# A change to a kernel

A Trainium2 kernel in Tile. Each change is traced through the code before it is run; then its result is given, and at the end why.

## The inputs

From the reference program:

~~~python
D_MODEL = 1024
BATCH = 1
SEQ = 512
DEPTH = 1
GRID_W = 64
CTX_LEN = 256
N_MIXERS = 4
EPS = 1e-6
N_MOD = 6
FNET_GROUPS = 4
FNET_GROUP_DIM = D_MODEL // FNET_GROUPS
NA_HEADS = 16
NA_HEAD_DIM = D_MODEL // NA_HEADS
NA_WIN_ROWS = 8
NA_WIN_COLS = 16
SG_CHUNK = 128
SG_GROUPS = 4
SG_DIM = D_MODEL
SG_GROUP_DIM = SG_DIM // SG_GROUPS
ATT_HEADS = 16
ATT_KV_HEADS = 4
ATT_GROUP = ATT_HEADS // ATT_KV_HEADS
ATT_HEAD_DIM = D_MODEL // ATT_HEADS
ATT_Q_BLOCK = 128
ROPE_THETA = 10000.0
FFN_DIM = 2816
FFN_CONV = 3
MIX_WIDTH = D_MODEL
RWKV_WIDTH = MIX_WIDTH // 2
POOL_WIDTH = MIX_WIDTH - RWKV_WIDTH
HEAD_SIZE = 64
N_HEADS = RWKV_WIDTH // HEAD_SIZE
D_DECAY_LORA = max(32, int(round(1.8 * RWKV_WIDTH ** 0.5 / 32)) * 32)
D_AAA_LORA = max(32, int(round(1.8 * RWKV_WIDTH ** 0.5 / 32)) * 32)
D_GATE_LORA = max(32, int(round(0.6 * RWKV_WIDTH ** 0.8 / 32)) * 32)
POOL_WINDOWS = (2, 4, 8, 16)
N_POOL_GROUPS = len(POOL_WINDOWS)
RWKV_COLS = sum(SPLIT_SIZES[:6])
def setup_inputs(seed=0):
    out = dict(first_inputs(seed))
    for name, value in second_inputs(seed + 1).items():
        if name != "x":
            out[name + "_2"] = value
    return out
def setup_inputs(seed=0):
    import zlib
    import numpy as np
    out = dict(_drawn_inputs(seed))
    spreads = {}
    factors = {'b_mod': 4.217,
     'g_norm_mix': 8.0,
     'g_norm_ffn': 7.515,
     'b_ffn_conv': 38.191,
     'w_lora_up_2': 7.835,
     'a0_2': 4.908,
     'ln_b_2': 8.0,
     'k_k_2': 3.08}
    for name, (base, spread) in spreads.items():
        noise = np.random.default_rng([zlib.crc32(name.encode()), seed]).standard_normal(out[name].shape)
        drawn = base * np.exp(spread * noise) if base else spread * noise
        out[name] = jnp.asarray(drawn.astype(out[name].dtype))
    for name, factor in factors.items():
        out[name] = (out[name] * factor).astype(out[name].dtype)
    return out
~~~

## The kernel

This version passes the check below. Parts that the changes do not touch are left out, as marked.

~~~python
import math
import numpy as np
import concourse.bass as bass
import concourse.tile as tile
from concourse import mybir
F32 = mybir.dt.float32
F32R = mybir.dt.float32r
F16 = mybir.dt.float16
AF = mybir.ActivationFunctionType
ALU = mybir.AluOpType
MULT, ADD, SUB = ALU.mult, ALU.add, ALU.subtract
P = 128
S = 512
D = 1024
KD = D // P
FF = 2816
NF = FF // P
THIRDS = ((0, 8), (8, 15), (15, 22))
NPAIR = 4
NCH = S // P
C0 = math.exp(-0.5)
FSCALE = 1.0 / math.sqrt(512.0 * 256.0)
_VEC = [
    ("c", 8), ("b_mod", 48), ("g_mix", 8), ("g_ffn", 8), ("cw0", 22), ("cw1", 22), ("cw2", 22), ("cb", 22),
    ("g_final", 8), ("n1", 8), ("nm", 8), ("n2", 8), ("nf", 8),
    ("mu_g0", 1), ("mu_g1", 1), ("mu_r", 4), ("mu_k", 4), ("mu_v", 4),
    ("w0", 4), ("a0", 4), ("k_k", 4), ("k_a", 4), ("r_k", 4), ("ln_w", 4), ("ln_b", 4), ("pool_scale", 4),
    ("eps", 1), ("gneps", 1), ("sgn", 1),
]
_OFF = {}
_n = 0
for _name, _w in _VEC:
    _OFF[_name] = (_n, _w)
    _n += _w
NV = _n
def _cols(v):
    return np.ascontiguousarray(np.reshape(v, (-1, P)).T)
def _blocks(w):
    k, m = w.shape
    return np.ascontiguousarray(w.reshape(k // P, P, m // P, P).transpose(2, 1, 0, 3)).reshape(m // P, P, k)
def _consts():
# ... lines 42 to 56 left out
    cnt = np.zeros((P, 64))
    for gi, win in enumerate((2, 4, 8, 16)):
        cnt[:, gi * 16:(gi + 1) * 16] = 1.0 / np.minimum(np.arange(1, 17), win)
    c32 = np.concatenate([ident, blk, strict, incl, cnt], axis=1).astype(f)
# ... lines 61 to 68 left out
_VP = np.concatenate([np.r_[j * P + 64:j * P + P, j * P:j * P + 64] for j in range(NPAIR)])
def _layout(inp):
# ... lines 71 to 80 left out
    def glu(g, u):
        return np.ascontiguousarray(np.stack([_blocks(g), _blocks(u)], axis=1))
    up = a["w_ffn_up"][0]
    out["gu0"] = glu(up[:, :FF], up[:, FF:])
    out["dn0"] = _blocks(a["w_ffn_down"][0])
    out["gu1"] = glu(a["ffn1_w_gate_2"][0], a["ffn1_w_up_2"][0])
    out["dn1"] = _blocks(a["ffn1_w_down_2"][0])
    out["gu2"] = glu(a["ffn2_w_gate_2"][0], a["ffn2_w_up_2"][0])
    out["dn2"] = _blocks(a["ffn2_w_down_2"][0])
    out["fnet"] = _blocks(a["w_fnet_out"][0])
    wo = a["w_out_2"][0]
# ... lines 92 to 107 left out
    vec = np.zeros((P, NV), f)
    def put(name, v):
        o, n = _OFF[name]
        vec[:, o:o + n] = _cols(v)
    put("c", a["c"][0])
    put("b_mod", a["b_mod"][0][mp])
    put("g_mix", a["g_norm_mix"][0])
    put("g_ffn", a["g_norm_ffn"][0])
    for t in range(3):
        put("cw%d" % t, a["w_ffn_conv"][0, t])
    put("cb", a["b_ffn_conv"][0])
    put("g_final", a["g_final"])
    put("n1", a["ffn1_norm_2"][0])
    put("nm", a["mix_norm_2"][0])
    put("n2", a["ffn2_norm_2"][0])
    put("nf", a["final_norm_2"])
    mu = a["mu_shift_2"][0]
    z = np.zeros(64, f)
    put("mu_g0", np.concatenate([mu[1536:1600], z]))
    put("mu_g1", np.concatenate([mu[1600:1696], z[:32]]))
    put("mu_r", mu[0:512])
    put("mu_k", mu[512:1024])
    put("mu_v", mu[1024:1536][_VP])
    for n in ("w0", "a0", "k_k", "k_a", "r_k", "pool_scale"):
        put(n, a[n + "_2"][0].reshape(-1))
    for n in ("ln_w", "ln_b"):
        put(n, a[n + "_2"][0][_VP])
    put("eps", np.full(P, 1e-6, f))
    put("gneps", np.full(P, 64e-5, f))
    sg = np.ones(P, f)
    sg[0] = -1.0
    put("sgn", sg)
    out["vec"] = vec
    out["lmat"], out["c32"], out["c16"] = _consts()
    return out
def _build(nc, tc, A, outT, tap=None):
    PSUM = bass.MemoryType.PSUM
    V, SC, G, PE = nc.vector, nc.scalar, nc.gpsimd, nc.tensor
    if tap is None:
        def tap(name, ap):
            pass
    def tt(out, a, b, op, eng=V):
        eng.tensor_tensor(out=out, in0=a, in1=b, op=op)
    def stt(out, a, s, b, op0, op1):
        V.scalar_tensor_tensor(out=out, in0=a, scalar=s, in1=b, op0=op0, op1=op1)
    def act(out, a, func, scale=1.0, bias=0.0):
        SC.activation(out=out, in_=a, func=func, scale=scale, bias=bias)
    def pool(name, bufs=1, space=None):
        cm = tc.tile_pool(name=name, bufs=bufs) if space is None else tc.tile_pool(name=name, bufs=bufs, space=space)
        return cm, cm.__enter__()
    pp_cm, pp = pool("pp")
    wp_cm, wp = pool("wp", 3)
    vec = pp.tile([P, NV], F32, name="vec")
    nc.sync.dma_start(out=vec, in_=A["vec"])
    def vc(name, j=0, n=1):
        o, w = _OFF[name]
        return vec[:, o + j:o + j + n]
    h = [pp.tile([P, S], F32, name=f"h{k}") for k in range(KD)]
    xh = [pp.tile([P, S], F32R, name=f"xh{k}") for k in range(KD)]
    xl = [pp.tile([P, S], F32R, name=f"xl{k}") for k in range(KD)]
    ones = pp.tile([P, P], F32, name="ones")
    V.memset(ones, 1.0)
    R1 = pp.tile([P, S], F32, name="R1")
    st_acc = pp.tile([P, S], F32, name="st_acc")
    st_last = pp.tile([P, S], F32, name="st_last")
    def wsplit(raw, n):
        wh = wp.tile([P, 1024], F32R, tag="wh", name="wh")
        SC.copy(wh[:, :n], raw[:, :n])
        wl = wp.tile([P, 1024], F32R, tag="wl", name="wl")
        tt(wl[:, :n], raw[:, :n], wh[:, :n].bitcast(F32), SUB)
        return wh, wl
    def wload(ap, n):
        raw = wp.tile([P, 1024], F32, tag="raw", name="raw")
        nc.sync.dma_start(out=raw[:, :n], in_=ap)
        return wsplit(raw, n)
    def gemm(ps, w, ks, rh, rl, first, last, k0=0):
        wh, wl = w
        n = len(ks)
        for i, k in enumerate(ks):
            cs = slice((k0 + i) * P, (k0 + i + 1) * P)
            f, l = first and i == 0, last and i == n - 1
            PE.matmul(ps, wh[:, cs], rh[k], start=f, stop=False)
            PE.matmul(ps, wh[:, cs], rl[k], start=False, stop=False)
            PE.matmul(ps, wl[:, cs], rh[k], start=False, stop=l)
    def split(k, src, scale):
        act(xh[k], src, AF.Copy, scale=scale)
        stt(xl[k], src, scale, xh[k].bitcast(F32), MULT, SUB)
    class Stat:
        def __init__(self, pool, name, acc=None, last=None, n=S, bufs=2, tag="st_sq"):
            self.pool, self.name, self.i, self.n, self.bufs, self.tag = pool, name, 0, n, bufs, tag
            self.acc = pool.tile([P, n], F32, name=name + "_acc") if acc is None else acc
            self.last = pool.tile([P, n], F32, name=name + "_last") if last is None else last
        def add(self, src, scale=1.0):
            if self.i == 0:
                act(self.acc, src, AF.Square, scale=scale)
            elif self.i == KD - 1:
                act(self.last, src, AF.Square, scale=scale)
            else:
                sq = self.pool.tile([P, self.n], F32, tag=self.tag, name="sq", bufs=self.bufs)
                act(sq, src, AF.Square, scale=scale)
                tt(self.acc, self.acc, sq, ADD, eng=G)
            self.i += 1
        def sums(self, ps):
            PE.matmul(ps, ones, self.acc, start=True, stop=False)
            PE.matmul(ps, ones, self.last, start=False, stop=True)
            return ps
    def rstd(ps, out, scale=1.0 / D):
        act(out, ps, AF.Sqrt, scale=scale, bias=vc("eps"))
        V.reciprocal(out=out, in_=out)
    cact = pp.tile([P, 8], F32, name="cact")
    act(cact, vc("c", 0, 8), AF.Silu)
    warm = pp.tile([P, 1], F32, name="warm")
    act(warm, vc("eps"), AF.Sqrt)
    def mod_steps(ci, out, on_pool, accp, rawt, tmpt, bank):
        acc = accp.tile([P, D], F32, tag="macc", name=f"macc{ci}", bufs=2 if ci < 5 else 1)
        for k in range(KD):
            raw = rawt()
            nc.sync.dma_start(out=raw, in_=A["w_mod"][ci, k])
            if k == 0:
                act(acc, raw, AF.Copy, scale=cact[:, 0:1])
            elif on_pool:
                t = tmpt()
                act(t, raw, AF.Copy, scale=cact[:, k:k + 1])
                tt(acc, acc, t, ADD, eng=G)
            else:
                stt(acc, raw, cact[:, k:k + 1], acc, MULT, ADD)
            yield
        for hh in range(2):
            pm = bank("pm").rearrange("p (j n) -> p j n", j=4)
            for j in range(4):
                cs = slice((hh * 4 + j) * P, (hh * 4 + j + 1) * P)
                PE.matmul(pm[:, j, 0:96], acc[:, cs], ones[:, 0:96], start=True, stop=True)
            tt(out[:, hh * 4:hh * 4 + 4], pm[:, :, 0], vc("b_mod", ci * 8 + hh * 4, 4), ADD)
        yield
    def run(gen):
        for _ in gen:
            pass
    dp_cm, dp = pool("dp")
    dh = [dp.tile([P, S], F32R, name=f"dh{k}") for k in range(KD)]
    dl_ = [dp.tile([P, S], F32R, name=f"dl{k}") for k in range(KD)]
    modt = [pp.tile([P, 8], F32, name=f"mod{i}") for i in range(6)]
    gt1, sc2, sh2, gt2 = modt[2:]
    gs2 = pp.tile([P, 8], F32, name="gs2")
    ps_cm, psp = pool("ps0", 1, PSUM)
    def mmb(name="mm"):
        return psp.tile([P, S], F32, tag="mm", name=name, bufs=7)
    def auxb(name="aux"):
        return psp.tile([P, S], F32, tag="aux", name=name, bufs=1)
    sp_cm, sp = pool("sp")
    xab = [sp.tile([P, D], F32, name=f"xab{i}") for i in range(4)]
    for i in (0, 2, 1, 3):
        nc.sync.dma_start(out=xab[i], in_=A["xab"][i])
    lm = sp.tile([P, 2, 1024], F32, name="lm")
    for i in range(2):
        nc.sync.dma_start(out=lm[:, i, :], in_=A["lmat"][i])
    ssq = sp.tile([P, 4], F32, name="ssq")
    rs = sp.tile([P, 4], F32, name="rs")
    rsg = sp.tile([P, 1], F32, name="rsg")
    xe = [sp.tile([P, D], F32, name=f"xe{i}") for i in range(2)]
    xeo = sp.tile([P, D], F32, name="xeo")
    xo = [xab[0], xab[1]]
    def tbt():
        return sp.tile([P, D], F32, tag="tb", name="tb", bufs=2)
    for i in range(2):
        for q in (i, 2 + i):
            junk = tbt()
            SC.activation(out=junk, in_=xab[q], func=AF.Square, accum_out=ssq[:, q:q + 1])
        act(rs[:, i:4:2], ssq[:, i:4:2], AF.Sqrt, scale=1.0 / D, bias=vc("eps"))
        V.reciprocal(out=rs[:, i:4:2], in_=rs[:, i:4:2])
# ... lines 277 to 279 left out
        if i == 0:
# ... lines 281 to 283 left out
            stt(xeo, xab[0], rs[:, 0:1], tb2, MULT, ADD)
        stt(xo[i], xab[i], rs[:, i:i + 1], tb, MULT, SUB)
    gs1 = sp.tile([P, 8], F32, name="gs1")
    cnt_raw = [0]
    def rawt():
        cnt_raw[0] += 1
        if cnt_raw[0] <= 16 and cnt_raw[0] % 5 in (0, 2, 4):
            return wp.tile([P, D], F32, tag="raw", name="mraw")
        return sp.tile([P, D], F32, tag="mraw", name="mraw", bufs=2)
    def mod_in(ci, on_pool):
        rt = (lambda: sp.tile([P, D], F32, tag="mrawp", name="mraw", bufs=2)) if on_pool else rawt
        return mod_steps(ci, modt[ci], on_pool, sp, rt, tbt, auxb)
    def mod_half(ci):
        run(mod_in(ci, False))
        stt(gs1[:, 4 * ci:4 * ci + 4], modt[ci][:, 0:4], 1.0, vc("g_mix", 4 * ci, 4), ADD, MULT)
    def ldft(ct):
        cs = slice(ct * P, (ct + 1) * P)
        ps = mmb("zps")
        for (a, b, l0) in ((0, 129, xe[0]), (129, 257, xeo)):
            PE.matmul(ps[:, a:b], l0[:, cs], lm[:, 0, a:b], start=True, stop=False)
            PE.matmul(ps[:, a:b], xe[1][:, cs], lm[:, 1, a:b], start=False, stop=True)
        PE.matmul(ps[:, 257:512], xo[0][:, cs], lm[:, 0, 257:512], start=True, stop=False)
        PE.matmul(ps[:, 257:512], xo[1][:, cs], lm[:, 1, 257:512], start=False, stop=True)
        return ps
    def zevac(ct, ps):
        z = sp.tile([P, S], F32, tag="Z", name="Z", bufs=4)
        act(z, ps, AF.Copy, scale=gs1[:, ct:ct + 1])
        stt(z[:, 0:1], modt[ct // 4][:, 4 + ct % 4:5 + ct % 4], 512.0 * FSCALE, z[:, 0:1], MULT, ADD)
        return z
    def ddft(ct, Z):
        t = ct % 2
        ps = mmb("gps")
        for u in range(2):
            PE.matmul(ps[:, 0:257], lm[:, u, 512 + t * P:512 + (t + 1) * P], Z[u][:, 0:257], start=u == 0, stop=u == 1)
# ... lines 318 to 320 left out
        gsn = sp.tile([P, 255], F32, tag="gsn", name="gsn", bufs=2)
        SC.copy(gsn, ps[:, 257:512])
        F = sp.tile([P, S], F32, tag="F", name="F", bufs=1)
        tt(F[:, 2:256:2], ps[:, 1:128], gsn[:, 0:127], SUB)
        tt(F[:, 510:256:-2], ps[:, 1:128], gsn[:, 0:127], ADD)
        tt(F[:, 1:256:2], ps[:, 129:257], gsn[:, 127:255], SUB)
        tt(F[:, 511:256:-2], ps[:, 129:257], gsn[:, 127:255], ADD)
        V.tensor_copy(F[:, 0:257:256], ps[:, 0:129:128])
        SC.copy(xh[ct], F)
        tt(xl[ct], F, xh[ct].bitcast(F32), SUB)
        tap(f"F{ct}", F)
    for hf in range(2):
        lps = [ldft(4 * hf + c) for c in range(4)]
        mod_half(hf)
        for g in (2 * hf, 2 * hf + 1):
            Z = [zevac(2 * g + t, lps[2 * (g % 2) + t]) for t in range(2)]
            for t in range(2):
                ddft(2 * g + t, Z)
    def later_pool():
        yield from mod_in(4, True)
    def later_dve():
        yield from mod_in(2, False)
        yield from mod_in(3, False)
        stt(gs2, sc2, 1.0, vc("g_ffn", 0, 8), ADD, MULT)
        yield
    lat = [later_pool(), later_dve()]
    def adv(*n):
        for g, c in zip(lat, n):
            for _ in range(c):
                next(g, None)
    for k in range(4):
        nc.sync.dma_start(out=h[k], in_=A["xT"][k])
    adv(0, 2)
    st = Stat(sp, "s1", st_acc, st_last, bufs=1)
    fps = []
    def fevac(m):
        stt(h[m], fps[m], gt1[:, m:m + 1], h[m], MULT, ADD)
        st.add(h[m])
    for m in range(KD):
        w = wload(A["fnet"][m], 1024)
        if m < 4:
            nc.sync.dma_start(out=h[m + 4], in_=A["xT"][m + 4])
        ps = mmb("fps")
        gemm(ps, w, range(KD), xh, xl, True, True)
        adv(1, 2)
        fps.append(ps)
        if m >= 4:
            fevac(m - 4)
    for m in range(4, KD):
        fevac(m)
    adv(99, 99)
    for m in range(KD):
        act(dh[m], h[m], AF.Copy, scale=gs2[:, m:m + 1])
        stt(dl_[m], h[m], gs2[:, m:m + 1], dh[m].bitcast(F32), MULT, SUB)
    sp_cm.__exit__(None, None, None)
    fp_cm, fp = pool("f0")
    Ra = fp.tile([P, S], F32, name="Ra")
    Rb = fp.tile([P, S], F32, name="Rb")
    def zmake():
        rstd(st.sums(auxb("s1")), Ra)
        for k in range(KD):
            zz = fp.tile([P, S], F32, tag="cv", name="zz", bufs=2)
            tt(zz, h[k], Ra, MULT)
            z2 = fp.tile([P, S], F32, tag="sl", name="z2", bufs=2)
            act(z2, zz, AF.Identity, scale=gs2[:, k:k + 1], bias=sh2[:, k:k + 1])
            SC.copy(xh[k], z2)
            tt(xl[k], z2, xh[k].bitcast(F32), SUB)
            tap(f"z{k}", z2)
    def ffn(fp, mmb, gu, dn, hidden, down_scale, post, late, first=None, halves=False):
        ring = {}
        def put(f, hm):
            hh = fp.tile([P, S], F32R, tag="hmh", name="hmh", bufs=11)
            SC.copy(hh, hm)
            hl = fp.tile([P, S], F32R, tag="hml", name="hml", bufs=11)
            tt(hl, hm, hh.bitcast(F32), SUB)
            ring[f] = (hh, hl)
        def emit_up(f):
            ws = [wload(A[gu][f, i], 1024) for i in range(2)]
            pss = [mmb(f"up{i}") for i in range(2)]
            if f == 0:
                for k in range(KD):
                    for i in range(2):
                        gemm(pss[i], ws[i], [k], xh, xl, k == 0, k == KD - 1, k0=k)
                late()
            else:
                for i in range(2):
                    gemm(pss[i], ws[i], range(KD), xh, xl, True, True)
            put(f, hidden(f, pss[0], pss[1]))
        nxt = 0 if first is None else first(put)
        for ti, (a, b) in enumerate(THIRDS):
            for f in range(nxt, min(b + 1, NF)):
                emit_up(f)
            nxt = min(b + 1, NF)
            lastt = ti == len(THIRDS) - 1
            for hv in range(2 if lastt and halves else 1):
                tok = slice(256 * hv, 256 * hv + 256) if lastt and halves else slice(0, S)
                rh = {f: ring[f][0][:, tok] for f in range(a, b)}
                rl = {f: ring[f][1][:, tok] for f in range(a, b)}
                for m in range(KD):
                    w = wload(A[dn][m, :, a * P:b * P], (b - a) * P)
                    ps = mmb("dps")[:, 0:tok.stop - tok.start]
                    gemm(ps, w, range(a, b), rh, rl, True, True)
                    stt(h[m][:, tok], ps, down_scale(m), h[m][:, tok], MULT, ADD)
                    if lastt:
                        post(m, tok)
    def conv_hidden(f, pg, pu):
        t = fp.tile([P, S], F32, tag="cv", name="cv", bufs=2)
        act(t, pg, AF.Identity, scale=vc("cw1", f), bias=vc("cb", f))
        stt(t[:, 1:S], pg[:, 0:S - 1], vc("cw0", f), t[:, 1:S], MULT, ADD)
        stt(t[:, 0:S - 1], pg[:, 1:S], vc("cw2", f), t[:, 0:S - 1], MULT, ADD)
        s = fp.tile([P, S], F32, tag="sl", name="sl", bufs=2)
        act(s, t, AF.Silu)
        hm = fp.tile([P, S], F32, tag="hm", name="hm", bufs=2)
        tt(hm, s, pu, MULT)
        next(mod5, None)
        return hm
    mod5 = mod_steps(5, gt2, False, fp, lambda: wp.tile([P, D], F32, tag="raw", name="mraw"), None, auxb)
    def first0(put):
        s2 = fp.tile([P, KD, 2], F32R, name="s2hl")
        SC.copy(s2[:, :, 0], sh2)
        tt(s2[:, :, 1], sh2, s2[:, :, 0].bitcast(F32), SUB)
        bsb = fp.tile([P, 4], F32, name="bsb")
        pss = {}
        bps = mmb("bps")
        for f in range(2):
            for i in range(2):
                w = wload(A["gu0"][f, i], 1024)
                j = 2 * f + i
                ps = pss[j] = mmb(f"fu{i}")
                gemm(ps, w, range(KD), dh, dl_, True, True)
                if j == 0:
                    zmake()
                for k in range(KD):
                    cs = slice(k * P, (k + 1) * P)
                    PE.matmul(bps[:, 4 * j:4 * j + 2], w[0][:, cs], s2[:, k, :], start=k == 0, stop=False)
                    PE.matmul(bps[:, 4 * j:4 * j + 2], w[1][:, cs], s2[:, k, :], start=False, stop=k == KD - 1)
        bv = bps[:, 0:16].rearrange("p (j n) -> p j n", n=4)
        b0 = fp.tile([P, 4], F32, name="b0")
        SC.copy(b0, bv[:, :, 0])
        tt(bsb, bv[:, :, 1], b0, ADD)
        for f in range(2):
            vv = []
            for i in range(2):
                t = fp.tile([P, S], F32, tag="uu", name="du", bufs=2)
                tt(t, pss[2 * f + i], Ra, MULT)
                act(t, t, AF.Identity, bias=bsb[:, 2 * f + i:2 * f + i + 1])
                vv.append(t)
            put(f, conv_hidden(f, vv[0], vv[1]))
        return 2
    gfn = fp.tile([P, 8], F32, name="gfn")
    tt(gfn, vc("g_final", 0, 8), vc("n1", 0, 8), MULT)
    sa, sb = Stat(fp, "s2a", st_acc, st_last), Stat(fp, "s2b")
    def post0(m, tok):
        split(m, h[m], gfn[:, m:m + 1])
        sa.add(h[m])
        sb.add(h[m], scale=vc("g_final", m))
    ffn(fp, mmb, "gu0", "dn0", conv_hidden, lambda m: gt2[:, m:m + 1], post0, None, first=first0)
    def late1():
        rstd(sa.sums(auxb("s2a")), Ra)
        tt(R1, Ra, Ra, MULT)
        tt(Rb, sb.sums(auxb("s2b")), R1, MULT)
        rstd(Rb, Rb)
        tt(R1, Ra, Rb, MULT)
        for k in range(KD):
            stt(h[k], h[k], vc("g_final", k), Ra, MULT, MULT)
            tap(f"x2_{k}", h[k])
    def glu_hidden(fp):
        def hidden(f, pg, pu):
            t = fp.tile([P, S], F32, tag="cv", name="cv", bufs=2)
            tt(t, pg, R1, MULT)
            s = fp.tile([P, S], F32, tag="sl", name="sl", bufs=2)
            act(s, t, AF.Silu)
            u = fp.tile([P, S], F32, tag="uu", name="uu", bufs=2)
            tt(u, pu, R1, MULT)
            hm = fp.tile([P, S], F32, tag="hm", name="hm", bufs=2)
            tt(hm, s, u, MULT, eng=G)
            return hm
        return hidden
    s3 = Stat(fp, "s3", st_acc, st_last)
    def post1(m, tok):
        split(m, h[m], vc("nm", m))
        s3.add(h[m])
        tap(f"x3_{m}", h[m])
    ffn(fp, mmb, "gu1", "dn1", glu_hidden(fp), lambda m: 0.5, post1, late1)
    fp_cm.__exit__(None, None, None)
    ps_cm.__exit__(None, None, None)
    dp_cm.__exit__(None, None, None)
    dr_cm = tc.tile_pool(name="dr", bufs=1, space=bass.MemoryType.DRAM)
    dr = dr_cm.__enter__()
    hres = [dr.tile([P, S], F32, name=f"hres{k}") for k in range(KD)]
    for k in range(KD):
        nc.gpsimd.dma_start(out=hres[k], in_=h[k])
    with tc.tile_pool(name="rk", bufs=1) as rk, tc.tile_pool(name="ps3", bufs=1, space=PSUM) as psp:
        c32 = rk.tile([P, 576], F32, name="c32")
        nc.gpsimd.dma_start(out=c32, in_=A["c32"])
        c16 = rk.tile([P, 1024], F16, name="c16")
        nc.gpsimd.dma_start(out=c16, in_=A["c16"])
        sm = rk.tile([P, 1536], F32, name="sm")
        nc.gpsimd.dma_start(out=sm, in_=A["small"])
# ... lines 520 to 523 left out
        om = rk.tile([P, 14], F32, name="om")
        o = _OFF["mu_g0"][0]
        V.tensor_scalar(out=om, in0=vec[:, o:o + 14], scalar1=-1.0, scalar2=1.0, op0=MULT, op1=ADD)
        nrk = rk.tile([P, 4], F32, name="nrk")
        V.tensor_scalar(out=nrk, in0=vc("r_k", 0, 4), scalar1=-1.0, scalar2=None, op0=MULT)
        omka = rk.tile([P, 4], F32, name="omka")
        V.tensor_scalar(out=omka, in0=vc("k_a", 0, 4), scalar1=-1.0, scalar2=1.0, op0=MULT, op1=ADD)
        Sb = [None] + [rk.tile([P, P], F32, name=f"S{i}") for i in (1, 2, 3)]
        for t in Sb[1:]:
            G.memset(t, 0.0)
        phis = [rk.tile([P, 2, P], F32, name="phi")]
        for t in phis:
            G.memset(t, 0.0)
        def T(tag, n=S, dt=F32, bufs=1):
            return rk.tile([P, n], dt, tag=tag, name=tag, bufs=bufs)
        def T4(tag, dt=F32, bufs=1):
            return rk.tile([P, NCH, P], dt, tag=tag, name=tag, bufs=bufs)
        def bank(tag):
            return psp.tile([P, S], F32, tag=tag, name=tag, bufs={"pj": 2, "mm": 4, "qq": 2}[tag])
        def ch(t):
            return t.rearrange("p (c n) -> p c n", c=NCH)
        def bc(m):
            return m.unsqueeze(1).to_broadcast([P, NCH, P])
        def mm4(ps, lhs, rhs):
            for c in range(NCH):
                PE.matmul(ps[:, c * P:(c + 1) * P], lhs(c), rhs(c), start=True, stop=True)
        def proj(mt):
            w = wload(A["win"][mt], 1024)
            ps = bank("pj")
            for k in range(KD):
                gemm(ps, w, [k], xh, xl, k == 0, k == KD - 1, k0=k)
                if k % 2:
                    yield
            return ps
        def shifted(mt, mi, tag, bufs=1):
# ... lines 559 to 570 left out
        def lora(base, rhs, j, tag):
            ps = bank(tag)
            PE.matmul(ps, sm[:, base + j * P:base + (j + 1) * P], rhs, start=True, stop=True)
            return ps
        R2 = rk.tile([P, S], F32, name="R2")
        L = {}
        prep, mid = {}, {}
        ys = [None] * 8
        def p_stage(j):
            if j == 0:
                L["g0"] = yield from shifted(0, 0, "g0")
                L["th"] = T("th")
                act(L["th"], L["g0"], AF.Tanh)
                L["sgm"] = yield from shifted(1, 1, "sgm")
                act(L["sgm"], L["sgm"], AF.Sigmoid)
            ps = lora(0, L["th"], j, "qq")
            sg = T("sg")
            act(sg, ps, AF.Sigmoid, bias=vc("w0", j))
# ... lines 589 to 593 left out
            for c in range(NCH):
                cs = slice(c * P, (c + 1) * P)
                V.tensor_tensor_scan(out=cum[:, cs], data0=ones, data1=sg[:, cs], initial=0.0, op0=MULT, op1=ADD)
            dl = T("dl", 528)[:, 0:516].rearrange("p (c n) -> p c n", c=NCH)
            cumc = ch(cum)
            tt(dl[:, :, 1:129], cumc, cumc[:, :, 63:64].to_broadcast([P, NCH, P]), SUB)
            V.tensor_scalar(out=dl[:, :, 0:1], in0=cumc[:, :, 63:64], scalar1=-1.0, scalar2=None, op0=MULT)
            gm = rk.tile([P, 4], F32, tag="gm", name="gm", bufs=2)
            tt(gm[:, 0:3], dl[:, 0:3, 128], cumc[:, 1:4, 63], ADD)
            act(gm[:, 0:3], gm[:, 0:3], AF.Exp, scale=-C0)
            em = rk.tile([P, NCH, P], F32, tag="sg", name="em")
            act(em, dl[:, :, 1:129], AF.Exp, scale=C0)
            ep = dl
            act(ep, dl, AF.Exp, scale=-C0)
            yield
            k = yield from shifted(2 + 3 * j, 6 + j, "k")
# ... lines 610 to 619 left out
            be = T("be")
            tt(be, kk, a, MULT, eng=G)
            tt(ch(be), ch(be), em, MULT, eng=G)
            kf = T("kf", bufs=2)
            act(kf, a, AF.Identity, scale=vc("k_a", j), bias=omka[:, j:j + 1])
            tt(kf, kf, k, MULT)
            ka = T("ka")
            tt(ch(ka), ch(kf), em, MULT, eng=G)
            al = kk
            tt(ch(al), ch(kk), ep[:, :, 0:128], MULT)
# ... lines 630 to 633 left out
            rkf = kf
            tt(rkf, r, kf, MULT, eng=G)
            yield
            v = yield from shifted(4 + 3 * j, 10 + j, "v", bufs=2)
            prep[j] = dict(al=al, be=be, ka=ka, rho=rho, rkf=rkf, v=v, gm=gm)
        def m_stage(j):
            d = prep[j]
            al, be, ka, rho, v, gm = d["al"], d["be"], d["ka"], d["rho"], d["v"], d["gm"]
            AR = rk.tile([P, NCH, 2, 2, P], F32, tag="AR", name="AR")
            for hh in range(2):
                q, z = slice(64 * hh, 64 * hh + 64), slice(64 - 64 * hh, 128 - 64 * hh)
                G.memset(AR[z, :, hh], 0.0)
                SC.copy(AR[q, :, hh, 0, :], ch(al)[q])
                SC.copy(AR[q, :, hh, 1, :], ch(rho)[q])
            AQ = rk.tile([P, NCH, 2, 2, P], F32, tag="AQ", name="AQ")
            BQ = rk.tile([P, NCH, 2, 2, P], F32, tag="BQ", name="BQ")
# ... lines 650 to 658 left out
            for hh in range(2):
# ... lines 660 to 662 left out
                tt(TT[hh], TT[hh], bc(id16), ADD)
                tt(AQ[:, :, hh, 0, :], AQ[:, :, hh, 0, :], bc(ident), ADD, eng=G)
            for hh in range(2):
                ps = bank("mm")
                mm4(ps, lambda c: TT[hh][:, c, :], lambda c: id16)
                Tm[hh] = T4(f"Tm{hh}", F16)
                SC.copy(Tm[hh], ch(ps))
            yield
            rh = [T4(f"rh{hh}") for hh in range(2)]
            vt, bt, kt = T("vt"), T("bt"), T("kt")
            def tokm(src, dst):
                ps = bank("mm")
                for c in range(NCH):
                    PE.transpose(ps[:, c * P:(c + 1) * P], src[:, c * P:(c + 1) * P], ident)
                if dst is not None:
                    SC.copy(dst, ps)
                else:
                    for hh in range(2):
                        q = slice(64 * hh, 64 * hh + 64)
                        SC.copy(rh[hh][:, :, q], ch(ps)[:, :, q])
            def gmat(hh):
                ps = bank("mm")
                mm4(ps, lambda c: BQ[:, c, hh, 0, :], lambda c: vt[:, c * P:(c + 1) * P])
                q = slice(64 - 64 * hh, 128 - 64 * hh)
                SC.mul(rh[hh][:, :, q], ch(ps)[:, :, q], -1.0)
# ... lines 688 to 727 left out
            X = [None, None]
# ... lines 729 to 748 left out
            rt = rk.tile([P, 3, P], F32, tag="rt", name="rt")
# ... lines 750 to 777 left out
            for hh in range(2):
                q = slice(64 * hh, 64 * hh + 64)
                tt(phi[q, :, q], ident[q, q].unsqueeze(1).to_broadcast([64, 2, 64]),
                   ps[q, 0:128].rearrange("p (c n) -> p c n", c=2), SUB)
            psi = rk.tile([P, 3, 64], F32, tag="psi", name="psi")
            for c in range(3):
# ... lines 784 to 786 left out
        def q_stage(j):
# ... lines 788 to 790 left out
            for c in range(3):
# ... lines 792 to 795 left out
                for hh in range(2):
                    q, z = slice(64 * hh, 64 * hh + 64), slice(64 - 64 * hh, 128 - 64 * hh)
                    if c == 0:
                        V.tensor_copy(Sb[1][q, z], psi[q, 0, :])
                    else:
                        stt(Sb[c + 1][q, z], ps[q, z], gm[q, c:c + 1], psi[q, c, :], MULT, ADD)
                PE.matmul(yps[:, c * P:(c + 1) * P], Sb[c + 1], rt[:, c, :], start=True, stop=True)
# ... lines 803 to 819 left out
            brk = rk.tile([P, P], F32, tag="brk", name="brk")
# ... lines 821 to 824 left out
            tt(bv, ps, d["v"], MULT)
            tt(y, y, bv, ADD, eng=G)
            yield
            ps = lora(1024, L["sgm"], j, "qq")
            yf = h[4 + j] if j < 3 else T("kk")
            tt(yf, y, ps, MULT)
            tap(f"yf{j}", yf)
            ys[j] = yf
            yield
        def pool_stage():
            wpl = wp.tile([P, 1024], F32, tag="raw", name="wpl")
            nc.sync.dma_start(out=wpl[:, 0:512], in_=A["wpool"])
            wpk = T("be")
            SC.copy(wpk, wpl[:, 0:512])
            for gi, win in enumerate((2, 4, 8, 16)):
                ps = yield from proj(14 + gi)
                cur = T("praw", 528)
# ... lines 842 to 846 left out
                while w < win:
                    nx = T("dl" if w in (1, 4) else "praw", 528)
                    G.memset(nx[:, 0:16], 0.0)
                    tt(nx[:, 16:528], cur[:, 16:528], cur[:, 16 - w:528 - w], ADD, eng=G)
                    cur = nx
                    w *= 2
# ... lines 853 to 866 left out
        def ysplit(k):
            src = ys[k]
            if k >= 4:
                yh[k], yl[k] = xh[k - 4], xl[k - 4]
            else:
                yh[k] = T(("be", "ka", "k", "praw")[k], (S, S, S, 528)[k], dt=F32R)[:, 0:S]
                yl[k] = T(("sg", "cum", "a", "psh")[k], dt=F32R)
            SC.copy(yh[k], src)
            tt(yl[k], src, yh[k].bitcast(F32), SUB)
            m = k - 4 if k >= 4 else k + 4
            nc.gpsimd.dma_start(out=h[m], in_=hres[m])
        yh, yl = {}, {}
        def wcat(parts):
            raw = wp.tile([P, 1024], F32, tag="raw", name="wraw")
            n = 0
            for ap, shape in parts:
                w = int(np.prod(shape))
                nc.sync.dma_start(out=raw[:, n:n + w].rearrange("p (m n) -> p m n", m=shape[0]), in_=ap)
                n += w
            return wsplit(raw, n)
        s4 = Stat(rk, "s4", st_acc, st_last, tag="rho")
        W = A["wout"]
        acc = {}
        def wout_stage():
            for m in range(6):
                w = wload(W[m], 1024)
                acc[m] = bank("mm" if m < 4 else "pj")
                for i, k in enumerate((4, 5, 6, 7, 0, 1, 2)):
                    gemm(acc[m], w, [k], yh, yl, i == 0, False, k0=k)
                    yield
        def wout_tail():
# ... lines 898 to 900 left out
            for m in (6, 7):
                acc[m] = bank("qq")
                gemm(acc[m], w, [4, 5, 6, 7], yh, yl, True, False, k0=4 * (m - 6))
            for m in range(KD):
                if m < 6:
                    gemm(acc[m], w3, [3], yh, yl, False, True, k0=m)
                else:
                    gemm(acc[m], w67, [0, 1, 2, 3], yh, yl, False, True, k0=4 * (m - 6))
                tt(h[m], h[m], acc[m], ADD)
                split(m, h[m], vc("n2", m))
                s4.add(h[m])
                tap(f"x4_{m}", h[m])
        def drive(main, *fill):
            fill = [[g, r, 0.0] for g, r in fill]
            for _ in main:
                for f in fill:
                    f[2] += f[1]
                    while f[2] >= 1.0 and f[0] is not None:
                        f[2] -= 1.0
                        if next(f[0], "end") == "end":
                            f[0] = None
            for f in fill:
                if f[0] is not None:
                    for _ in f[0]:
                        pass
        drive(p_stage(0))
        for j in range(NPAIR):
            fills = [(p_stage(j + 1) if j < 3 else pool_stage(), 0.6)]
            if j > 0:
                fills.insert(0, (q_stage(j - 1), 0.4))
# ... lines 931 to 937 left out
    fp_cm, fp = pool("f2")
    ps_cm, psp = pool("ps4", 8, PSUM)
    def mm2(name="mm"):
        return psp.tile([P, S], F32, tag="mm", name=name)
    def late2():
        rstd(s4.sums(mm2("s4")), R1)
    s5 = [Stat(fp, f"s5{i}", n=256) for i in range(2)]
    hn = [None] * KD
    R5 = [fp.tile([P, 256], F32, name=f"R5{i}") for i in range(2)]
    def post2(m, tok):
        hv = tok.start // 256
        if m == 0 and hv == 0:
            act(warm, warm, AF.Sqrt)
        s5[hv].add(h[m][:, tok])
        if m % 2:
            hn[m] = fp.tile([P, 256], F32, tag="hn", name="hn", bufs=4)
            act(hn[m], h[m][:, tok], AF.Copy, scale=vc("nf", m))
        if m == KD - 1:
            rstd(s5[hv].sums(mm2("s5")[:, 0:256]), R5[hv])
            for k in range(KD):
                ot = fp.tile([P, 256], F32, tag="ot", name="ot", bufs=8)
                if k % 2:
                    tt(ot, hn[k], R5[hv], MULT, eng=G)
                else:
                    stt(ot, h[k][:, tok], vc("nf", k), R5[hv], MULT, MULT)
                eng = nc.sync if k % 2 == 0 else nc.scalar
                eng.dma_start(out=outT[k][:, tok], in_=ot)
    ffn(fp, mm2, "gu2", "dn2", glu_hidden(fp), lambda m: 0.5, post2, late2, halves=True)
    ps_cm.__exit__(None, None, None)
    fp_cm.__exit__(None, None, None)
    wp_cm.__exit__(None, None, None)
    pp_cm.__exit__(None, None, None)
def kernel(**inputs):
    import concourse.bacc as bacc
    from concourse.bass_utils import run_bass_kernel_spmd
    arrays = _layout(inputs)
    nc = bacc.Bacc("TRN2", target_bir_lowering=False, num_devices=1)
    A = {k: nc.dram_tensor("in_" + k, v.shape, mybir.dt.from_np(v.dtype), kind="ExternalInput").ap()
         for k, v in arrays.items()}
    outT = nc.dram_tensor("out_0", (KD, P, S), F32, kind="ExternalOutput").ap()
    with tile.TileContext(nc) as tc:
        _build(nc, tc, A, outT)
    r = run_bass_kernel_spmd(nc, [{"in_" + k: v for k, v in arrays.items()}], core_ids=[0])
# ... lines 981 to 983 left out
~~~

## The check

Each version is built for the chip and then run in the instruction-level simulator with its race detector on. The run must end, and the outputs must be finite and agree with the reference within bounds. A version can fail by a data race, a semaphore race, a deadlock, NaN or inf, wrong values, a read of memory that it has not written, or a refusal by the build. The simulator fills memory that was never written with NaN and refuses most reads of bytes that still belong to an earlier tile. Tile gives a tile its slot at its first write; tiles of one tag take their slots in the order in which the code first writes them, while other ready work may be reordered; a deadlock over slots is found when the kernel is built. The race detector takes semaphore waits and drains, with what follows from them, as order. Queue order serves between TensorE's matmuls and transposes, except in the row-tile case below; on another engine it does not order a compute instruction's write after an earlier compute instruction's read, whatever the distance. It also counts as data races, when nothing orders them, two engines on one PSUM bank and 32-partition quadrant, reads included; two matmuls from different row tiles of one tiling mode into one bank and quadrant; and two Pool instructions in which different Q7 cores both read or both write the same 16 partitions, the cores being counted from each operand's start partition. A wait on an engine's compute instruction covers its earlier compute instructions. Most reads of SBUF or PSUM bytes last written under another tensor's name are refused, padding included.

## Change 1, to the kernel above

~~~diff
--- before.py
+++ after.py
@@ -15,7 +15,8 @@
 KD = D // P
 FF = 2816
 NF = FF // P
-THIRDS = ((0, 8), (8, 15), (15, 22))
+THIRDS = ((0, 6), (6, 12), (12, 17), (17, 22))
+RB = 8
 NPAIR = 4
 NCH = S // P
 C0 = math.exp(-0.5)
@@ -170,10 +171,14 @@
     R1 = pp.tile([P, S], F32, name="R1")
     st_acc = pp.tile([P, S], F32, name="st_acc")
     st_last = pp.tile([P, S], F32, name="st_last")
+    extra = [(None, 0), 0]
     def wsplit(raw, n):
-        wh = wp.tile([P, 1024], F32R, tag="wh", name="wh")
+        xp, per = extra[0]
+        extra[1] += 1
+        wpl = xp if xp is not None and extra[1] % (3 + per) >= 3 else wp
+        wh = wpl.tile([P, 1024], F32R, tag="wh", name="wh", bufs=3 if wpl is wp else per)
         SC.copy(wh[:, :n], raw[:, :n])
-        wl = wp.tile([P, 1024], F32R, tag="wl", name="wl")
+        wl = wpl.tile([P, 1024], F32R, tag="wl", name="wl", bufs=3 if wpl is wp else per)
         tt(wl[:, :n], raw[:, :n], wh[:, :n].bitcast(F32), SUB)
         return wh, wl
     def wload(ap, n):
@@ -243,8 +248,8 @@
         for _ in gen:
             pass
     dp_cm, dp = pool("dp")
-    dh = [dp.tile([P, S], F32R, name=f"dh{k}") for k in range(KD)]
-    dl_ = [dp.tile([P, S], F32R, name=f"dl{k}") for k in range(KD)]
+    tw = [[dp.tile([P, 2 * S], F32R, name=f"tw{j}{i}") for i in range(4)] for j in range(2)]
+    dh, dl_ = [[t[k // 2][:, (k % 2) * S:(k % 2 + 1) * S] for k in range(KD)] for t in tw]
     modt = [pp.tile([P, 8], F32, name=f"mod{i}") for i in range(6)]
     gt1, sc2, sh2, gt2 = modt[2:]
     gs2 = pp.tile([P, 8], F32, name="gs2")
@@ -375,7 +380,6 @@
     sp_cm.__exit__(None, None, None)
     fp_cm, fp = pool("f0")
     Ra = fp.tile([P, S], F32, name="Ra")
-    Rb = fp.tile([P, S], F32, name="Rb")
     def zmake():
         rstd(st.sums(auxb("s1")), Ra)
         for k in range(KD):
@@ -386,17 +390,82 @@
             SC.copy(xh[k], z2)
             tt(xl[k], z2, xh[k].bitcast(F32), SUB)
             tap(f"z{k}", z2)
-    def ffn(fp, mmb, gu, dn, hidden, down_scale, post, late, first=None, halves=False):
+    H0, H1 = slice(0, 256), slice(256, 512)
+    def combos(fp, th, tl):
+        for i in range(4):
+            lo, hi = [fp.tile([P, S], F32, tag="uu", name="xs", bufs=2) for _ in range(2)]
+            for t, k in ((lo, i), (hi, i + 4)):
+                tt(t, xh[k].bitcast(F32), xl[k].bitcast(F32), ADD, eng=G)
+            tm = fp.tile([P, 4, 256], F32, tag="sa", name="tm", bufs=1)
+            tt(tm[:, 0], lo[:, H1], lo[:, H0], SUB, eng=G)
+            tt(tm[:, 2], hi[:, H1], lo[:, H1], SUB, eng=G)
+            tt(tm[:, 1], hi[:, H1], tm[:, 0], SUB, eng=G)
+            tt(tm[:, 3], hi[:, H0], tm[:, 1], SUB, eng=G)
+            tm = tm.rearrange("p a b -> p (a b)")
+            SC.copy(th[i], tm)
+            tt(tl[i], tm, th[i].bitcast(F32), SUB)
+    def up_seven(fp, mmb, ap, th, tl):
+        rg, ru = [wp.tile([P, 1024], F32, tag="raw", name="raw") for _ in range(2)]
+        for i, r in enumerate((rg, ru)):
+            nc.sync.dma_start(out=r, in_=ap[i])
+        c0, c1 = slice(0, 512), slice(512, 1024)
+        sa = fp.tile([P, 1024], F32, tag="sa", name="sa", bufs=1)
+        sb = fp.tile([P, 1024], F32, tag="sb", name="sb", bufs=1)
+        wa = wsplit(rg, 1024)
+        tt(sa[:, c0], rg[:, c0], ru[:, c0], SUB)
+        tt(sb[:, c0], ru[:, c0], ru[:, c1], ADD)
+        tt(sa[:, c1], sb[:, c0], rg[:, c0], SUB)
+        tt(sb[:, c1], rg[:, c1], sa[:, c1], SUB)
+        ws = wsplit(sa, 1024)
+        wq = wsplit(sb, 1024)
+        wu = wsplit(ru[:, c1], 512)
+        a, b, c, d = [mmb(n)[:, H0] for n in ("pa", "pb", "pc", "pd")]
+        def prod(ps, w, half, rh, rl, first):
+            for i in range(4):
+                cs = slice(half * 512 + i * P, half * 512 + (i + 1) * P)
+                PE.matmul(ps, w[0][:, cs], rh(i), start=first and i == 0, stop=False, skip_group_check=True)
+                PE.matmul(ps, w[0][:, cs], rl(i), start=False, stop=False, skip_group_check=True)
+                PE.matmul(ps, w[1][:, cs], rh(i), start=False, stop=i == 3, skip_group_check=True)
+        def x(k0, hv):
+            return lambda i: xh[k0 + i][:, hv], lambda i: xl[k0 + i][:, hv]
+        def tx(j):
+            cs = slice(256 * j, 256 * j + 256)
+            return lambda i: th[i][:, cs], lambda i: tl[i][:, cs]
+        vw = fp.tile([P, S], F32, tag="vw", name="vw", bufs=1)
+        gt = fp.tile([P, S], F32, tag="cv", name="gt", bufs=2)
+        ut = fp.tile([P, S], F32, tag="uu", name="ut", bufs=2)
+        prod(a, wa, 0, *x(0, H0), True)
+        SC.copy(vw[:, H0], a)
+        prod(b, ws, 1, *tx(1), True)
+        tt(vw[:, H0], vw[:, H0], b, ADD)
+        prod(c, ws, 0, *tx(2), True)
+        tt(vw[:, H1], vw[:, H0], c, ADD)
+        prod(d, wq, 0, *tx(0), True)
+        tt(ut[:, H1], vw[:, H1], d, ADD)
+        prod(a, wa, 1, *x(4, H0), False)
+        SC.copy(gt[:, H0], a)
+        prod(c, wu, 0, *tx(3), False)
+        tt(ut[:, H0], vw[:, H0], c, ADD)
+        prod(d, wq, 1, *x(4, H1), False)
+        tt(gt[:, H1], vw[:, H0], d, ADD)
+        return gt, ut
+    def ffn(fp, mmb, gu, dn, hidden, down_scale, post, late, first=None, halves=False, nconv=2, tw=None, wx=1):
         ring = {}
+        extra[0] = (fp, wx)
         def put(f, hm):
-            hh = fp.tile([P, S], F32R, tag="hmh", name="hmh", bufs=11)
+            hh = fp.tile([P, S], F32R, tag="hmh", name="hmh", bufs=RB)
             SC.copy(hh, hm)
-            hl = fp.tile([P, S], F32R, tag="hml", name="hml", bufs=11)
+            hl = fp.tile([P, S], F32R, tag="hml", name="hml", bufs=RB)
             tt(hl, hm, hh.bitcast(F32), SUB)
             ring[f] = (hh, hl)
         def emit_up(f):
+            if f >= nconv:
+                put(f, hidden(f, *up_seven(fp, mmb, A[gu][f], *tw), True))
+                return
             ws = [wload(A[gu][f, i], 1024) for i in range(2)]
             pss = [mmb(f"up{i}") for i in range(2)]
+            if f == nconv - 1:
+                combos(fp, *tw)
             if f == 0:
                 for k in range(KD):
                     for i in range(2):
@@ -423,15 +492,16 @@
                     stt(h[m][:, tok], ps, down_scale(m), h[m][:, tok], MULT, ADD)
                     if lastt:
                         post(m, tok)
-    def conv_hidden(f, pg, pu):
-        t = fp.tile([P, S], F32, tag="cv", name="cv", bufs=2)
+        extra[0] = (None, 0)
+    def conv_hidden(f, pg, pu, seven=False):
+        t = fp.tile([P, S], F32, tag="cw", name="cv", bufs=1)
         act(t, pg, AF.Identity, scale=vc("cw1", f), bias=vc("cb", f))
         stt(t[:, 1:S], pg[:, 0:S - 1], vc("cw0", f), t[:, 1:S], MULT, ADD)
         stt(t[:, 0:S - 1], pg[:, 1:S], vc("cw2", f), t[:, 0:S - 1], MULT, ADD)
         s = fp.tile([P, S], F32, tag="sl", name="sl", bufs=2)
         act(s, t, AF.Silu)
         hm = fp.tile([P, S], F32, tag="hm", name="hm", bufs=2)
-        tt(hm, s, pu, MULT)
+        tt(hm, s, pu, MULT, eng=G if seven else V)
         next(mod5, None)
         return hm
     mod5 = mod_steps(5, gt2, False, fp, lambda: wp.tile([P, D], F32, tag="raw", name="mraw"), None, auxb)
@@ -474,10 +544,11 @@
         split(m, h[m], gfn[:, m:m + 1])
         sa.add(h[m])
         sb.add(h[m], scale=vc("g_final", m))
-    ffn(fp, mmb, "gu0", "dn0", conv_hidden, lambda m: gt2[:, m:m + 1], post0, None, first=first0)
+    ffn(fp, mmb, "gu0", "dn0", conv_hidden, lambda m: gt2[:, m:m + 1], post0, None, first=first0, nconv=4, tw=tw)
     def late1():
         rstd(sa.sums(auxb("s2a")), Ra)
         tt(R1, Ra, Ra, MULT)
+        Rb = fp.tile([P, S], F32, tag="cw", name="Rb", bufs=1)
         tt(Rb, sb.sums(auxb("s2b")), R1, MULT)
         rstd(Rb, Rb)
         tt(R1, Ra, Rb, MULT)
@@ -485,13 +556,13 @@
             stt(h[k], h[k], vc("g_final", k), Ra, MULT, MULT)
             tap(f"x2_{k}", h[k])
     def glu_hidden(fp):
-        def hidden(f, pg, pu):
-            t = fp.tile([P, S], F32, tag="cv", name="cv", bufs=2)
+        def hidden(f, pg, pu, seven=False):
+            t = pg if seven else fp.tile([P, S], F32, tag="cv", name="cv", bufs=2)
             tt(t, pg, R1, MULT)
             s = fp.tile([P, S], F32, tag="sl", name="sl", bufs=2)
             act(s, t, AF.Silu)
-            u = fp.tile([P, S], F32, tag="uu", name="uu", bufs=2)
-            tt(u, pu, R1, MULT)
+            u = pu if seven else fp.tile([P, S], F32, tag="uu", name="uu", bufs=2)
+            tt(u, pu, R1, MULT, eng=G if seven else V)
             hm = fp.tile([P, S], F32, tag="hm", name="hm", bufs=2)
             tt(hm, s, u, MULT, eng=G)
             return hm
@@ -501,7 +572,7 @@
         split(m, h[m], vc("nm", m))
         s3.add(h[m])
         tap(f"x3_{m}", h[m])
-    ffn(fp, mmb, "gu1", "dn1", glu_hidden(fp), lambda m: 0.5, post1, late1)
+    ffn(fp, mmb, "gu1", "dn1", glu_hidden(fp), lambda m: 0.5, post1, late1, tw=tw)
     fp_cm.__exit__(None, None, None)
     ps_cm.__exit__(None, None, None)
     dp_cm.__exit__(None, None, None)
@@ -954,15 +1025,17 @@
             act(hn[m], h[m][:, tok], AF.Copy, scale=vc("nf", m))
         if m == KD - 1:
             rstd(s5[hv].sums(mm2("s5")[:, 0:256]), R5[hv])
+            ob = [fp.tile([P, 1024], F32, tag=t, name="ob", bufs=1) for t in ("sa", "sb")]
             for k in range(KD):
-                ot = fp.tile([P, 256], F32, tag="ot", name="ot", bufs=8)
+                ot = ob[k // 4][:, k % 4 * 256:k % 4 * 256 + 256]
                 if k % 2:
                     tt(ot, hn[k], R5[hv], MULT, eng=G)
                 else:
                     stt(ot, h[k][:, tok], vc("nf", k), R5[hv], MULT, MULT)
                 eng = nc.sync if k % 2 == 0 else nc.scalar
                 eng.dma_start(out=outT[k][:, tok], in_=ot)
-    ffn(fp, mm2, "gu2", "dn2", glu_hidden(fp), lambda m: 0.5, post2, late2, halves=True)
+    ffn(fp, mm2, "gu2", "dn2", glu_hidden(fp), lambda m: 0.5, post2, late2, halves=True,
+        tw=[[fp.tile([P, 2 * S], F32R, name=f"tw{j}{i}") for i in range(4)] for j in range(2)])
     ps_cm.__exit__(None, None, None)
     fp_cm.__exit__(None, None, None)
     wp_cm.__exit__(None, None, None)
~~~

### Trace

Step 1. The diff, hunk by hunk.
- `THIRDS` becomes four groups, (0,6) (6,12) (12,17) (17,22); `RB = 8`.
- `extra` and `wsplit`: some `wh`/`wl` tiles move to the `fp` pool, with `bufs=per`.
- `dh`/`dl_` become half views of eight [128,1024] tiles `tw`.
- `Rb` moves into `late1` under tag "cw".
- New `combos` and `up_seven` use tags "uu", "sa", "sb", "vw", "cv", "raw" and four "mm" banks.
- `ffn`: ring tags go from 11 to `RB` slots; `nconv`, `tw`, `wx` are added.
- `conv_hidden`: `t` moves to tag "cw" with one slot, and the product goes to Pool when `seven`. `glu_hidden` works in place when `seven`.
- Call sites pass `tw`. `post2` stages output in "sa"/"sb". The last `ffn` gets its own `tw`.

Step 2. Does the seven-product algebra hold? Name the weights A11=`rg` c0, A12=`rg` c1, A21=`ru` c0, A22=`ru` c1, and the inputs B11, B12 (k 0-3, H0/H1), B21, B22 (k 4-7). The code gives `sa` = [A11-A21, S2] and `sb` = [S1, S4], with S1=A21+A22, S2=S1-A11, S4=A12-S2. `tm` holds T1=B12-B11, T2=B22-T1, T3=B22-B12 and B21-T2.
- `vw` H0 = P1+S2T2.
- `vw` H1 adds (A11-A21)T3.
- `ut` H1 adds S1T1, the up product for H1.
- `gt` H0 = P1+A12B21, from bank `a`.
- `ut` H0 = `vw` H0 + `c`, with `c` = (A11-A21)T3 + A22(B21-T2), the up product for H0.
- `gt` H1 = `vw` H0 + S1T1 + S4B22.

All four outputs are Winograd's form, and the slice offsets `half * 512 + i * P` match the k order, including `wu` at half 0.

Step 3. Are the resumed groups sound in PSUM? `prod(a, wa, 1, *x(4, H0), False)` runs with `start=False` after `a` was opened and read. The Trainium skill's PSUM page says a matmul without `first_mm` adds where the bit is set, and that engine reads and writes leave the bits alone. Each of `a`..`d` has its own bank, so no other `first_mm` clears it. The sum is correct, and Tile orders the copy before the rewrite. Each VectorE instruction here takes one PSUM input. Pool operands (`xh`, `xl`, `s`, `ut`, `R1`) are all SBUF.

Step 4. Can the four live splits in `up_seven` exhaust slots? With `per`=1 the test is `extra[1] % 4 >= 3`, so any four consecutive splits are three in `wp` and one in `fp`. `wa`, `ws`, `wq`, `wu` then occupy exactly 3+1 slots, and earlier holders' matmuls all precede them in the code. Two raws fit in three slots. No cycle follows.

Step 5. Does the ring fit in 8? Group 0 emits f=0..6, 7 tiles. Group 1 holds 6..12, also 7. Group 2 holds 12..17 (6), and group 3 holds 17..21 (5). f=8 needs f=0's slot, whose readers are group 0's downs, emitted earlier. It fits.

Step 6. Space in `f0`, in bytes per partition.
- `pp`: h, xh, xl 49152; vec 996; ones 512; three stats tiles 6144; small tiles about 300. That makes about 57100.
- `wp`: 36864. `dp`: 32768.
- `f0`: ring 32768; Ra 2048; cv 4096; cw 2048; sl, uu, hm 12288; sa, sb 8192; vw 2048; wh, wl 8192; macc 4096; s2b 4096; st_sq 4096; small about 200. That makes about 84170.

The total is about 210900 against about 208 KiB, so it fits. `f2` sums to about 112640 + 93960 = 206600, which also fits.

Step 7. `combos` is called at `f == nconv - 1`. For gu0 that is f=3, after `zmake` wrote `xh`/`xl` and after the gemms on `dh`/`dl_` in `first0`; Tile orders the overwrite of those same `tw` tiles. For gu1 and gu2 it is f=1. `th`/`tl` are written before f>=`nconv` reads them.

Step 8. Who writes `gt2` before its first read? `down_scale` for gu0 is `gt2[:, m:m + 1]`, read in `stt(h[m][:, tok], ps, down_scale(m), ...)`. The only writer is `mod5 = mod_steps(5, gt2, ...)`, advanced once per `next(mod5, None)` in `conv_hidden`. The generator yields after each of k=0..7, eight yields. The ninth `next` runs the `for hh in range(2)` block, whose `tt(out[:, hh * 4:hh * 4 + 4], ...)` writes `gt2`.

Count the calls before the first down product. `first0` calls `conv_hidden` for f=0,1 and returns 2. With the old (0,8), the loop ran f=2..8, 7 more, 9 in all, so the write was emitted just in time. With (0,6) the loop is `range(2, 7)`, f=2..6, 5 more, 7 in all. At that point `mod5` has only accumulated k=0..6 into `macc5`.

The down loop of group 0 then emits eight `stt` instructions that read `gt2` columns 0..7. The write comes at the ninth call, f=8, inside group 1.

Step 9. Could another line write `gt2` earlier? `gt1, sc2, sh2, gt2 = modt[2:]` makes it `modt[5]`. `mod_half` covers 0 and 1, `later_pool` 4, `later_dve` 2 and 3. No memset touches `modt`. `conv_hidden` still steps `mod5` once per call, `up_seven` and `combos` do not step it, and `late` is None here. The body of `ffn` is fully printed, and no left-out line lies between `mod5` and that loop. Dependencies follow the traced order, so the later write cannot serve the earlier reads. The suspicion stands.

Step 10. Remaining places. `Rb` in "cw" is written after the last `conv_hidden` tile is dead. `ob` in `post2` takes "sa" then "sb", after `up_seven`'s last use; the second half waits for the first half's output DMAs, emitted earlier. In-place `tt(u, pu, R1, ...)` on Pool and its reader share partitions, and Tile adds the wait. Nothing further found.

Step 11. One fault is found, certain on every schedule: the first group's down updates in the first FFN read `gt2`, a tile with no earlier writer, because the shorter first group steps `mod5` seven times where nine are needed. The forecast is a read of never-written memory; NaN in `h` would be its shape if the read itself were let through.

Verdict before the run: it reads memory that it has not written, or goes out of bounds (chance of passing: 4 in 100).

### Result

The version read memory that it had not written, or went out of bounds.

~~~text
RuntimeError: Attempt to read data for sbuf tensor mod5_112 (id: 50) accessed memory that's uninitialized
~~~

## Trying a fix

Step 8 found it: `mod5_112` in the message is `gt2`, alias `modt[5]`, read by group 0's down updates after seven steps of `mod5` where the ninth writes it. A repair must supply nine steps before that; two steps in each `conv_hidden` call keep the new `THIRDS`.

~~~diff
--- before.py
+++ after.py
@@ -503,5 +503,6 @@
         hm = fp.tile([P, S], F32, tag="hm", name="hm", bufs=2)
         tt(hm, s, pu, MULT, eng=G if seven else V)
-        next(mod5, None)
+        for _ in range(2):
+            next(mod5, None)
         return hm
     mod5 = mod_steps(5, gt2, False, fp, lambda: wp.tile([P, D], F32, tag="raw", name="mraw"), None, auxb)
~~~

Seven calls now give fourteen steps; the ninth, in the call for f=4, writes all eight columns of `gt2` before the first down update. Later steps find the generator exhausted and return None. No tile or tag is added; two `raw` loads in a row still have readers that precede the next first write, and `aux` is free. The remaining risk is a fault in the seven-product path that the stopped run never reached. Chance of passing: 87 in 100.

The patched version passed the check.

The pass confirms the cure for the simulator; the patched version was not run on a chip. The patch adds no wait of its own. It gives up one `mod5` step per call; `run(mod5)` before the first down loop is another place, untested. The forecast's "that the stopped run never reached" is false: the down updates of group 0 need the tiles of f=4 and f=5, both from `up_seven`. What the stopped run did not reach includes that path in the two later FFNs.

## Why change 1 failed

The deciding rule is the check's: most reads of never-written memory are refused, this one by the down updates included, and a write that the code places later cannot serve it. Before the change, `(0, 8)` gave exactly nine calls of `conv_hidden` ahead of the first down loop, with no call to spare. A chip would be harmed too: by the code's order, the first group's down products would be scaled by whatever bytes lay in that tile (not run).

The trace in hindsight. The forecast was right about a read of never-written memory. Steps 8 and 9 decided it and hold. The read itself was refused, so the NaN in `h` mentioned in step 11 was never seen. The pass of the patched version shows, for the build and the simulator alone, that the places weighed in steps 3 to 7 and 10 raise no fault there; it does not measure the space totals. Step 9 leaned on the printed lines for the absence of another writer, and the message and the pass agree with that.

To carry over. When a change alters how many calls come before a consumer, as new loop group sizes do, count the `next` steps of any generator advanced inside those calls, and check that each write that a read needs is still emitted before that read.
